# Sequence block with mLSTM, Hyena, MLP, modulated attention and expert retrieval

A Trainium2 kernel in Tile, and a series of changes to it. Each change is traced through the code, then its result is given.

The kernel processes 256 tokens of width 1024 in four scopes: `b1` (convolution, Hyena and mLSTM mixing), `b2` (an MLP with squared ReLU), `b3` (attention and window pooling) and `b4` (expert retrieval). Many weights stream by DMA into `raw` tiles, are split into a high and a low part in `whi` and `wlo`, and `mm3` adds three products into PSUM banks, many of them handed out in rotation by `bank()`. Beside this, `ada` loads 48 units of a modulation matrix into `rada` tiles; ScalarE scales each by `silc`, GpSimd adds it into one of six `mods` tiles, and `ada_sum` sums a tile over its partitions with a matmul against `ones`. Pools are opened and closed with the scopes, so later pools reuse the bytes of earlier ones. Semaphores and slot waits are derived from the reads and writes of each tile, and `tc.keep_in_program_order` pins single activations to their place in the code.

## The kernel

This version passes the check below. Parts that the changes do not touch are left out, as marked.

~~~python
import math
from contextlib import ExitStack
import numpy as np
import concourse.bass as bass
import concourse.tile as tile
from concourse import mybir
F32 = mybir.dt.float32
F32R = mybir.dt.float32r
I32 = mybir.dt.int32
U32 = mybir.dt.uint32
BF = mybir.dt.bfloat16
F16 = mybir.dt.float16
AF = mybir.ActivationFunctionType
OP = mybir.AluOpType
AX = mybir.AxisListType
S = 256
D = 1024
EPS = 1e-6
MAGIC = 12582912.0
RSQRT = (0.6758666038513184, 520012000.0, 1.6168338060379028, 2.0819191932678223, 1.9504718780517578)
NEG = -1e30
GATE = 32768.0
NBLK = 128
LEAD = 33
LAST = 3
SCRATCH = 44
_COLS = {}
# ... lines 28 to 36 left out
CHUNKS = (("conv", 10), ("mv", 2), ("mo", 2), ("wout", 4), ("w1", 16), ("w2", 16),
          ("qkvu", 8), ("wout2", 4), ("wq", 8))
def kernel_body(tc, A, out):
    nc = tc.nc
    V, SC, G, PE = nc.vector, nc.scalar, nc.gpsimd, nc.tensor
    PS = bass.MemoryType.PSUM
# ... lines 43 to 47 left out
    with ExitStack() as top:
        res = top.enter_context(tc.tile_pool(name="res", bufs=1))
        actp = top.enter_context(tc.tile_pool(name="actp", bufs=1))
        tiny = top.enter_context(tc.tile_pool(name="tiny", bufs=2))
        xstack = ExitStack()
        xp = xstack.enter_context(tc.tile_pool(name="xp", bufs=1))
        pacc = top.enter_context(tc.tile_pool(name="pacc", bufs=1, space=PS))
        rings = [3, 0, 0, 0]
        def cycle(i, names):
            rings[i] += 1
            return pacc.tile([128, 512], F32, name=names[rings[i] % len(names)])
        def bank():
            return cycle(1, [f"bank{i}" for i in range(rings[0])])
        def hbank():
            return cycle(2, ("acc0", "acc1"))
        def mbank():
            return cycle(3, ("acc2", "acc3", "bank3"))
        turn = [0]
        def aux():
            turn[0] += 1
            return pacc.tile([128, 512], F32, name=f"acc{turn[0] % 4}")
        x = [xp.tile([128, D], F32, name=f"x{t}") for t in range(2)]
        for t in range(2):
            nc.sync.dma_start(x[t], A["x"][t])
        cols = res.tile([128, colmap["all"][1]], F32, name="cols")
        nc.sync.dma_start(cols, A["cols"])
        cst = res.tile([128, 128], F32, name="cst")
        nc.sync.dma_start(cst, A["ident"])
        def col(name, i):
            a, _ = colmap[name]
            return cols[:, a + i:a + i + 1]
        ident = cst
        ones = res.tile([128, 128], F32, name="ones")
        V.memset(ones, 1.0)
        def rsqrt(dst, ss, n, scale):
            v = tiny.tile([128, 8], F32, name="rs_v")[:, :n]
            t = tiny.tile([128, 8], F32, name="rs_t")[:, :n]
# ... lines 85 to 87 left out
            def square():
                if n == 1:
                    V.scalar_tensor_tensor(t, dst, v, dst, op0=OP.mult, op1=OP.mult)
                else:
                    V.tensor_mul(t, dst, dst)
                    V.tensor_mul(t, t, v)
# ... lines 94 to 98 left out
        def sum_squares(src, scr):
            ss = tiny.tile([128, 3], F32, name="ss")
# ... lines 101 to 107 left out
        def row_rstd(src, scr):
            r = tiny.tile([128, 1], F32, name="rstd")
            rsqrt(r, sum_squares(src, scr), 1, 1.0 / D)
            return r
        def act_tile():
            act_tile.t = actp.tile([128, 8, 2, 256], F32R, name="act")
            return act_tile.t[:, :, 0, :], act_tile.t[:, :, 1, :]
# ... lines 115 to 124 left out
        def transposed_tile(src, t, hi, lo, scale, ks=range(8), reverse=False):
            ts = slice(t * 128, t * 128 + 128)
            for k0 in ks[::4]:
                p = bank()
                qs = {k: p[:, k % 4 * 128:k % 4 * 128 + 128] for k in range(k0, k0 + 4)}
                for k, q in qs.items():
                    PE.transpose(q, src[:, k * 128:k * 128 + 128], ident)
                for k, q in qs.items():
                    if reverse:
                        q = q[:, ::-1]
                    SC.activation(hi[:, k, ts], q, AF.Copy, scale=scale(k))
                    V.scalar_tensor_tensor(lo[:, k, ts], q, scale(k), hi[:, k, ts].bitcast(F32), op0=OP.mult,
                                           op1=OP.subtract)
        def bcast(name, t):
            a = A[name]
            nc.sync.dma_start(t, bass.AP(tensor=a.tensor, offset=a.offset, ap=[[0, 128], [1, a.shape[-1]]]))
            return t
        streams = ExitStack()
        raw = streams.enter_context(tc.tile_pool(name="raw", bufs=3, side="right"))
        whl = streams.enter_context(tc.tile_pool(name="whl", bufs=3, side="right"))
        more = ExitStack()
        whl2 = more.enter_context(tc.tile_pool(name="whl2", bufs=2, side="right"))
        ring = [0, [whl] * 3 + [whl2] * 2]
        rawring = [0, [raw] * 3]
        def load(name, i):
            pool = rawring[1][rawring[0] % len(rawring[1])]
            rawring[0] += 1
            r = pool.tile([128, 2048], F32, name="raw")
            nc.sync.dma_start(r, A["ws"][base[name] + i])
            return r
        def split(r, half, eng=V):
            pool = ring[1][ring[0] % len(ring[1])]
            ring[0] += 1
            h = pool.tile([128, 1024], F32R, name="whi")
            l = pool.tile([128, 1024], F32R, name="wlo")
            src = r[:, half * 1024:half * 1024 + 1024]
            SC.copy(h, src)
            eng.tensor_sub(l, src, h.bitcast(F32))
            return h, l
        def chunk(r, eng=(V, V)):
            hs = [split(r, 0, eng[0]), split(r, 1, eng[1])]
            def at(c, n):
                h, l = hs[c // 1024]
                c %= 1024
                return h[:, c:c + n], l[:, c:c + n]
            return at
        def mm3(o, lh, ll, rh, rl, start, stop):
            PE.matmul(o, ll, rh, start=start, stop=False)
            PE.matmul(o, lh, rl, start=False, stop=False)
            PE.matmul(o, lh, rh, start=False, stop=stop)
        def chan_pair(w, act):
            p, (hi, lo) = bank(), act
            for u in range(2):
                for k in range(8):
                    mm3(p[:, u * 256:u * 256 + 256], *w(k * 256 + u * 128, 128), hi[:, k, :], lo[:, k, :],
                        k == 0, k == 7)
            return p[:, :256], p[:, 256:]
        silc = xp.tile([128, 8], F32, name="silc")
        units = [0, 0]
        mods = {}
        g2keep = tc.dram_tile([128, D], F32, name="g2keep")
        def rada():
            units[1] += 1
            return ada.pools[units[1] % len(ada.pools)].tile([128, D], F32, name="rada")
        def ada(n):
            for _ in range(min(n, 48 - units[0])):
                v, k = divmod(units[0], 8)
                units[0] += 1
                if k == 0:
                    mods[v] = pm.tile([128, D], F32, name=f"mod{v}")
                    G.memset(mods[v], 0.0)
                    nc.sync.dma_start(mods[v][0:1, :], A["b_ada"][:, v * D:v * D + D])
                r = rada()
                nc.sync.dma_start(r, A["ada"][8 * v + k])
                tc.keep_in_program_order(SC.activation(r, r, AF.Copy, scale=silc[:, k:k + 1]))
                G.tensor_add(mods[v], mods[v], r)
        def ada_sum(v):
            m = mods[v]
            for n in range(2):
                p = bank()
                PE.matmul(p, ones, m[:, n * 512:n * 512 + 512], start=True, stop=True)
                SC.copy(m[:, n * 512:n * 512 + 512], p)
            if v in (1, 4):
                V.scalar_tensor_tensor(m, m, 1.0, bcast("norm1" if v == 1 else "norm2", rada()), op0=OP.add,
                                       op1=OP.mult)
        with ExitStack() as b1:
            p1 = b1.enter_context(tc.tile_pool(name="p1", bufs=1))
            s1 = b1.enter_context(tc.tile_pool(name="s1", bufs=2))
            yp = b1.enter_context(tc.tile_pool(name="yp", bufs=1))
            pas = ExitStack()
            pa = pas.enter_context(tc.tile_pool(name="pa", bufs=1))
            filt = ExitStack()
            p0 = filt.enter_context(tc.tile_pool(name="p0", bufs=1, side="right"))
            wgate = raw.tile([128, 2048], F32, name="raw")
            nc.sync.dma_start(wgate[:, :1024], A["wg"])
            hn = act_tile()
            scr = [p0.tile([128, D], F32, name=n) for n in ("ev", "od")]
# ... lines 222 to 225 left out
            g = p1.tile([128, 256], F32, name="g")
# ... lines 227 to 232 left out
            gf, ab, bc, cm, av = (p1.tile([64, 256], F32, name=n) for n in ("gf", "ab", "bc", "cm", "av"))
# ... lines 234 to 237 left out
            tc.keep_in_program_order(SC.activation(silc, cols[:, colmap["c"][0]:colmap["c"][1]], AF.Silu))
            V.scalar_tensor_tensor(gf, gf, 0.0, ab, op0=OP.min, op1=OP.subtract)
            G.memset(bc, 0.0)
            G.memset(cm, 0.0)
# ... lines 242 to 246 left out
            nm = p1.tile([64, 256], F32, name="ab")
            V.scalar_tensor_tensor(nm, bc, -1.0, cm, op0=OP.mult, op1=OP.subtract)
            V.tensor_scalar(cm, cm, -1.0, None, op0=OP.mult)
            aT = p1.tile([128, 2, 36], F32, name="aT")
            enm = p1.tile([128, 2, 36], F32, name="enm")
# ... lines 252 to 260 left out
            cv = {}
            tok = {}
            order = [("conv", j) for j in (4, 5, 0, 1, 2, 3)] + [("mv", 0), ("mv", 1)]
            order += [("conv", j) for j in range(6, 10)] + [("mo", 0), ("mo", 1)]
            ready = []
            def take(*which):
                for _ in range(2 - len(ready)):
                    if order:
                        ready.append((order[0], chunk(load(*order.pop(0)), (V, G))))
                at, w = ready.pop(0)
                assert at == which
                return w
            def conv_chunk(j):
                later = []
                w = take("conv", j)
                for u, p in enumerate(chan_pair(w, hn)):
                    i = 2 * j + u
                    first = pa.tile([128, 256], F32, name=f"cv{i}") if i < 8 else s1.tile([128, 256], F32, name="cvh")
                    SC.activation(first, p, AF.Identity, scale=col("cw1", i), bias=col("cb", i))
                    V.scalar_tensor_tensor(first[:, 1:], p[:, :255], col("cw0", i), first[:, 1:], op0=OP.mult,
                                           op1=OP.add)
                    if i < 8:
                        cv[i] = first
                        V.scalar_tensor_tensor(first[:, :255], p[:, 1:], col("cw2", i), first[:, :255], op0=OP.mult,
                                               op1=OP.add)
                        SC.activation(first, first, AF.Silu)
                        continue
                    r = s1.tile([128, 256], F32, name="cvr", bufs=4)
                    V.scalar_tensor_tensor(r[:, :128], p[:, 1:129], col("cw2", i), first[:, :128], op0=OP.mult,
                                           op1=OP.add)
                    V.scalar_tensor_tensor(r[:, 255:128:-1], p[:, 129:], col("cw2", i), first[:, 128:255],
                                           op0=OP.mult, op1=OP.add)
                    V.tensor_copy(r[:, 128:129], first[:, 255:])
                    grp, c = divmod(i - 8, 4)
                    if c == 0:
                        tok[grp] = p1.tile([128, 2, 512], F32, name=f"tok{grp}")
                    later.append((grp, c, r))
                def tokens():
                    q = bank()
                    for u, (grp, c, r) in enumerate(later):
                        for t in range(2):
                            PE.transpose(q[:, (2 * u + t) * 128:(2 * u + t) * 128 + 128], r[:, t * 128:t * 128 + 128],
                                         ident)
                    grp, c, _ = later[0]
                    SC.copy(tok[grp][:, :, c * 128:c * 128 + 256].rearrange("p t (u c) -> p u t c", u=2),
                            q.rearrange("p (u t c) -> p u t c", u=2, t=2))
                return tokens
            def tok_major(name, evac):
                ps = [bank(), bank()]
                for c in range(2):
                    w = take(name, c)
                    for kk in range(4):
                        k = 4 * c + kk
                        for t in range(2):
                            s = slice(t * 128, t * 128 + 128)
                            mm3(ps[t], hn[0][:, k, s], hn[1][:, k, s], *w(kk * 512, 512), k == 0, k == 7)
                    if c == 1:
                        for t in range(2):
                            evac(t, ps[t])
                    yield
            hyf = p0.tile([64, 256 + 64 * 3 + 2048], F32, name="hyf")
            nc.sync.dma_start(hyf, A["hyf"])
            tok4 = conv_chunk(4)
            masks = p0.tile([128, 256], F32, name="kk")
            nc.sync.dma_start(masks, A["masks"])
            identb = p1.tile([128, 128], BF, name="identb")
            G.tensor_copy(identb, ident)
            maskb = p1.tile([128, 256], BF, name="maskb")
# ... lines 329 to 331 left out
            def sine(i):
                p = hbank()[:64, :256]
                PE.matmul(p, hyf[:, 256 + 64 * i:320 + 64 * i], prev[0], start=True, stop=True)
                arg = p0.tile([64, 256], F32, name="arg")
                V.tensor_scalar(arg, p, col("fb", i)[:64], col("freq", i)[:64], op0=OP.add, op1=OP.mult)
                kk = p0.tile([128, 256], F32, name="kk")[:64]
# ... lines 338 to 340 left out
                V.scalar_tensor_tensor(arg, kk, -(2 * math.pi - 6.28125), arg, op0=OP.mult, op1=OP.add)
                V.tensor_scalar(arg, arg, 3.1415925, -3.1415925, op0=OP.min, op1=OP.max)
                nh = p0.tile([64, 256], F32, name="nh")
                SC.activation(nh, arg, AF.Sin)
                prev[0] = nh
            w4 = hyf[:, 448:]
            fdft = p0.tile([128, 512], F32, name="fdft")
            nc.sync.dma_start(fdft, A["fdft"])
            window = p0.tile([128, 1024], F32, name="window")
            nc.sync.dma_start(window, A["window"])
            dft = p1.tile([128, 1024], F32, name="dft")
            nc.sync.dma_start(dft, A["dft"])
            def filters(o):
                ev, od = (p0.tile([128, 2, 512], F32, name=n) for n in ("ev", "od"))
                for t in range(2):
# ... lines 356 to 359 left out
                    kf, kb = (p0.tile([128, 512], F32, name=n) for n in ("kf", "kb"))
# ... lines 361 to 363 left out
                    if t == 0:
                        nc.sync.dma_start(kb[0:1, :], A["filt_bias"][:, o * 512:o * 512 + 512])
                    V.tensor_add(ev[:, t], kf, kb)
                    V.tensor_sub(od[:, t], kf, kb)
                for i, src in enumerate((ev, od)):
# ... lines 369 to 372 left out
                    e = p0.tile([128, 512], F32, name="ek")
                    SC.copy(e, pe)
                    s0, s1_ = spec[o, 0, i], spec[o, 1, i] = [p1.tile([128, 512], F32, name=f"sp{o}{k}{i}")
                                                             for k in range(2)]
                    V.tensor_add(s0, e, po)
                    if i == 0:
                        V.tensor_sub(s1_, e, po)
                    else:
                        V.tensor_sub(s1_, po, e)
            sine(0)
# ... lines 383 to 394 left out
            filt.close()
            hy = ExitStack()
            pb_ = hy.enter_context(tc.tile_pool(name="pb", bufs=2, side="right"))
            def fold(z):
                sd = pb_.tile([128, 2, 512], F32, name="sd")
                V.tensor_add(sd[:, 0], z[:, 0], z[:, 1])
                V.tensor_sub(sd[:, 1], z[:, 0], z[:, 1])
                return sd
            def hyena(o, z):
                sd = fold(z)
                ab_ = pb_.tile([128, 2, 2, 512], F32, name="ab", bufs=1)
                for k in range(2):
                    up, um = hbank(), hbank()
                    PE.matmul(up, dft[:, k * 128:k * 128 + 128], sd[:, k], start=True, stop=True)
                    PE.matmul(um, dft[:, 256 + k * 128:384 + k * 128], sd[:, 1 - k], start=True, stop=True)
                    kc, ks = spec[o, k, 0], spec[o, k, 1]
                    for i, (ka, kb) in enumerate(((kc, ks), (ks, kc))):
                        t0, t1 = (pb_.tile([128, 512], F32, name=n) for n in ("t0", "t1"))
                        V.tensor_mul(t0, um, kb)
                        V.tensor_mul(t1, up, ka)
                        if i == 0:
                            V.tensor_add(ab_[:, k, 0], t1, t0)
                        else:
                            V.tensor_sub(ab_[:, k, 1], t0, t1)
                pA, pB = hbank(), hbank()
                for i, p in enumerate((pA, pB)):
                    for k in range(2):
                        m = 512 + (256 * (i ^ k)) + k * 128
                        PE.matmul(p, dft[:, m:m + 128], ab_[:, k, i ^ k], start=k == 0, stop=k == 1)
                yA = pb_.tile([128, 512], F32, name="yA", bufs=1)
                SC.copy(yA, pA)
                zz = pb_.tile([128, 2, 512], F32, name="sd")
                V.tensor_add(zz[:, 0], yA, pB)
                V.tensor_sub(zz[:, 1], yA, pB)
                return zz
            mv = [pa.tile([128, 4, 129], F32, name=f"mv{t}") for t in range(2)]
            mo = [pa.tile([128, 512], F32, name=f"mo{t}") for t in range(2)]
            for t in range(2):
                G.memset(mv[t][:, :, 128:], 1.0)
            for _ in tok_major("mv", lambda t, p: SC.copy(mv[t][:, :, :128], p.rearrange("p (h c) -> p h c", h=4))):
                pass
            blk = {(0, 0, 0): 0, (0, 0, 1): 128, (0, 1, 1): 256, (1, 0, 0): 0, (1, 1, 0): 128, (1, 1, 1): 256}
            yy = x
            def mlstm_weights(h):
                sp = mbank()
                for st in range(2):
                    PE.matmul(sp[:, st * 256:st * 256 + 256], cv[4 + h][:, st * 128:st * 128 + 128], cv[h],
                              start=True, stop=True)
                ws = []
                for d in range(2):
                    r = h + 32 * d
                    e = mbank()
                    sel = ident[:64, r:r + 1].to_broadcast([64, 128])
                    cols_of = ((0, 128, 0), (128, 384, 0)) if d else ((0, 256, 0), (256, 384, 128))
                    w = pa.tile([128, 384], F32, name="w", bufs=4)
                    for st, (a, b, t0) in enumerate(cols_of):
                        dg = 256 * st
                        PE.matmul(e[:, a:b], sel, cm[:, t0:t0 + b - a], start=True, stop=False)
                        PE.matmul(e[:, dg:dg + 128], identb, maskb[:, 128 * d:128 * d + 128], start=False, stop=True)
                        tc.keep_in_program_order(SC.activation(w[:, a:b], e[:, a:b], AF.Exp, bias=aT[:, st, r:r + 1]))
                        V.scalar_tensor_tensor(w[:, a:b], w[:, a:b], 128 ** -0.5,
                                               sp[:, st * 256 + t0:st * 256 + t0 + b - a], op0=OP.mult, op1=OP.mult)
                    ws.append(w)
                return ws
            def mlstm_heads(h, ws):
                hs = slice(h * 128, h * 128 + 128)
                for d in range(2):
                    r, w = h + 32 * d, ws[d]
                    nb = mbank()
                    for t in range(2):
                        st = [s for s in range(2) if (d, s, t) in blk]
                        for s in st:
                            c = blk[d, s, t]
                            PE.matmul(nb[:, t * 129:t * 129 + 129], w[:, c:c + 128], mv[s][:, h, :],
                                      start=s == st[0], stop=s == st[-1])
                    nv = nb[:, :258].rearrange("p (t c) -> p t c", t=2)
                    den = s1.tile([128, 2], F32, name="den")
                    SC.activation(den, nv[:, :, 128], AF.Abs)
                    V.tensor_max(den, den, enm[:, :, r])
                    V.reciprocal(den, den)
                    for t in range(2):
                        if d == 0:
                            SC.activation(yy[t][:, hs], nv[:, t, :128], AF.Copy, scale=den[:, t:t + 1])
                        else:
                            V.scalar_tensor_tensor(yy[t][:, hs], nv[:, t, :128], den[:, t:t + 1], yy[t][:, hs],
                                                   op0=OP.mult, op1=OP.add)
            tc.keep_in_program_order(SC.activation(enm, enm, AF.Exp))
            z = hyena(0, tok[0])
            w0 = mlstm_weights(0)
            tok6 = conv_chunk(6)
            mlstm_heads(0, w0)
            w1 = mlstm_weights(1)
            tok7 = conv_chunk(7)
            tok6()
            mlstm_heads(1, w1)
            w2 = mlstm_weights(2)
            tok8 = conv_chunk(8)
            tok7()
            V.tensor_mul(z, z, tok[1])
            z = hyena(1, z)
            mlstm_heads(2, w2)
            w3 = mlstm_weights(3)
            tok9 = conv_chunk(9)
            tok8()
            mlstm_heads(3, w3)
            gate = tok_major("mo", lambda t, p: SC.activation(mo[t], p, AF.Sigmoid))
            next(gate)
            tok9()
            for t in range(2):
                V.tensor_mul(z[:, t], z[:, t], tok[2][:, t])
                sq = pb_.tile([128, 512], F32, name="t0")
                SC.activation(sq, z[:, t], AF.Square)
                ss = s1.tile([128, 8], F32, name="hss")
                V.tensor_reduce(ss, sq.rearrange("p (g c) -> p g c", g=8), axis=AX.X, op=OP.add)
                rs = s1.tile([128, 8], F32, name="hrs")
                rsqrt(rs, ss, 8, 1.0 / 64)
                V.tensor_mul(yy[t][:, 512:].rearrange("p (h c) -> p h c", h=8),
                             z[:, t].rearrange("p (h c) -> p h c", h=8), rs[:, :, None].to_broadcast([128, 8, 64]))
            next(gate)
            yt_ = yp.tile([128, 8, 2, 256], F32R, name="yt")
            yt = (yt_[:, :, 0, :], yt_[:, :, 1, :])
            for t in range(2):
                transposed_tile(yy[t], t, *yt, lambda k: col("ynorm", k), range(4, 8), t == 1)
            for t in range(2):
                hm = yy[t][:, :512]
                V.tensor_mul(hm, hm, mo[t])
                sq = pb_.tile([128, 512], F32, name="t0")
                ss = s1.tile([128, 4], F32, name="gss")
# ... lines 523 to 525 left out
                rs = s1.tile([128, 4], F32, name="grs")
# ... lines 527 to 529 left out
                transposed_tile(yy[t], t, *yt, lambda k: col("ynorm", k), range(4))
            hy.close()
            pas.close()
            pe = b1.enter_context(tc.tile_pool(name="pe", bufs=1))
            for t in range(2):
                nc.sync.dma_start(x[t], A["x"][t])
            mid = ExitStack()
            pm = mid.enter_context(tc.tile_pool(name="pm", bufs=1, side="right"))
            xs = [pm.tile([128, D], F32, name=f"xs{t}") for t in range(2)]
            halves = [slice(n * 512, n * 512 + 512) for n in range(2)]
            def out_proj(name, act, order, late, eng=(V, V)):
                acc = [[pacc.tile([128, 512], F32, name=f"acc{2 * t + n}") for n in range(2)] for t in range(2)]
# ... lines 542 to 559 left out
            def sum_halves(src, keep=lambda ins: ins):
                ss = tiny.tile([128, 3], F32, name="ss")
                for n in range(2):
                    junk = pm.tile([128, 512], F32, name="junk", bufs=2)
                    keep(SC.activation(junk, src[n], AF.Square, accum_out=ss[:, n:n + 1]))
                V.tensor_add(ss[:, 2:3], ss[:, 0:1], ss[:, 1:2])
                return ss[:, 2:3]
            def residual(t, acc, gain, lacks=None):
                ss = sum_halves(acc)
                for n, s in enumerate(halves):
                    if lacks is None:
                        V.tensor_mul(xs[t][:, s], acc[n], gain[:, s])
                    else:
                        V.scalar_tensor_tensor(xs[t][:, s], acc[n], lacks[0], gain[:, s], op0=OP.mult, op1=OP.mult)
                r = tiny.tile([128, 1], F32, name="rstd")
                rsqrt(r, ss, 1, 1.0 / D if lacks is None else lacks[1])
                for s in halves:
                    V.scalar_tensor_tensor(x[t][:, s], xs[t][:, s], r, x[t][:, s], op0=OP.mult, op1=OP.add)
            def tok_pairs(ws, act, space):
                turned = {}
                for t in range(2):
                    ts = slice(t * 128, t * 128 + 128)
                    for j, w in enumerate(ws):
# ... lines 583 to 585 left out
                        turned[j, t] = space(256)
                        SC.copy(turned[j, t], p)
                pairs = []
                for j in range(len(ws)):
                    q = bank()
                    for t in range(2):
                        for u in range(2):
                            PE.transpose(q[:, u * 256 + t * 128:u * 256 + t * 128 + 128],
                                         turned[j, t][:, u * 128:u * 128 + 128], ident)
                    pairs.append((q[:, :256], q[:, 256:]))
                return pairs
            gain = bcast("norm_mix_post", pe.tile([128, D], F32, name="gain"))
# ... lines 598 to 600 left out
            hm = act_tile()
            for t in range(2):
                residual(t, acc[t], gain)
                transposed_tile(x[t], t, hm[0], hm[1], lambda k: col("mlp_pre", k))
        with ExitStack() as b2:
            p2 = b2.enter_context(tc.tile_pool(name="p2", bufs=1))
            raw2 = b2.enter_context(tc.tile_pool(name="raw2", bufs=2))
            rawring[1] = [raw] * 3 + [raw2] * 2
            s2 = b2.enter_context(tc.tile_pool(name="s2", bufs=2))
            ada.pools = [b2.enter_context(tc.tile_pool(name="ra", bufs=4))]
            gain = bcast("norm_mlp_post", p2.tile([128, D], F32, name="gain"))
            lacks = []
            def first_rms():
                for t in range(2):
                    r, k = (p2.tile([128, 1], F32, name=f"{n}{t}") for n in ("la", "lk"))
                    rsqrt(r, sum_halves([x[t][:, s] for s in halves], tc.keep_in_program_order), 1, 1.0 / D)
                    V.tensor_mul(r, r, r)
                    V.scalar_tensor_tensor(k, r, -RSQRT[0] / D, r, op0=OP.mult, op1=OP.mult)
                    lacks.append((r, k))
            def relu2(pair):
                hs = []
                for u, p in enumerate(pair):
                    rl = s2.tile([128, 256], F32, name="relu")
                    SC.activation(rl, p, AF.Relu)
                    V.scalar_tensor_tensor(rl, p, 0.0, rl, op0=OP.max, op1=OP.mult)
                    hh = s2.tile([128, 256], F32R, name=f"hh{u}")
                    hl = s2.tile([128, 256], F32R, name=f"hl{u}")
                    SC.copy(hh, rl)
                    V.tensor_sub(hl, rl, hh.bitcast(F32))
                    hs.append((hh, hl))
                return hs
            hs = [relu2(p) for p in tok_pairs([chunk(load("w1", c), (G, G)) for c in range(2)], hm,
                                               lambda n: s2.tile([128, n], F32, name="turned", bufs=4))]
            acc = [[pacc.tile([128, 512], F32, name=f"acc{2 * t + n}") for n in range(2)] for t in range(2)]
            def w2_part(c, w, kk, t):
                s = slice(t * 128, t * 128 + 128)
                for n in range(2):
                    mm3(acc[t][n], hs[c][kk][0][:, s], hs[c][kk][1][:, s], *w(kk * 1024 + n * 512, 512),
                        c == 0 and kk == 0, c == 15 and kk == 1)
            ws2 = {}
            for c in range(16):
                if c == 14:
                    hs.append(relu2(chan_pair(chunk(load("w1", 15)), hm)))
                ws2[c] = chunk(load("w2", c), (V, V) if c else (G, G))
                if 0 < c < 14:
                    hs.append(relu2(chan_pair(chunk(load("w1", c + 1)), hm)))
                if c < 14:
                    for kk in range(2):
                        for t in range(2):
                            w2_part(c, ws2[c], kk, t)
                else:
                    for kk in range(2):
                        w2_part(c, ws2[c], kk, 0)
                if c == 1:
                    first_rms()
                if 0 < c < 15:
                    ada(3)
                if c in (6, 9, 12):
                    ada_sum(c // 3 - 2)
            for c in (14, 15):
                for kk in range(2):
                    w2_part(c, ws2[c], kk, 1)
            def modulated(i, t, h):
                r = tiny.tile([128, 1], F32, name="rstd")
                rsqrt(r, sum_halves([x[t][:, s] for s in halves]), 1, 1.0 / D)
                ts = slice(t * 128, t * 128 + 128)
                for n, s in enumerate(halves):
                    V.scalar_tensor_tensor(xs[t][:, s], x[t][:, s], r, mods[3 * i + 1][:, s], op0=OP.mult, op1=OP.mult)
                    V.tensor_add(xs[t][:, s], xs[t][:, s], mods[3 * i][:, s])
                    p = bank()
                    for k in range(4):
                        PE.transpose(p[:, k * 128:k * 128 + 128], xs[t][:, n * 512 + k * 128:n * 512 + k * 128 + 128],
                                     ident)
                    p = p.rearrange("p (k t) -> p k t", k=4)
                    SC.copy(h[0][:, 4 * n:4 * n + 4, ts], p)
                    V.tensor_sub(h[1][:, 4 * n:4 * n + 4, ts], p, h[0][:, 4 * n:4 * n + 4, ts].bitcast(F32))
            hn = act_tile()
            for t in range(2):
                residual(t, acc[t], gain, lacks[t])
                if t == 0:
                    ada_sum(3)
                    ada_sum(4)
                modulated(0, t, hn)
        rawring[1] = [raw] * 3
        xkeep = [tc.dram_tile([128, D], F32, name=f"xkeep{t}") for t in range(2)]
        with ExitStack() as b3:
            p3 = b3.enter_context(tc.tile_pool(name="p3", bufs=1))
            s3 = b3.enter_context(tc.tile_pool(name="s3", bufs=2))
            ada.pools = [b3.enter_context(tc.tile_pool(name="ra", bufs=2))]
            dbias = p3.tile([128, 8, 384], F32, name="dbias")
            va = [p3.tile([128, 512], F32, name=f"va{t}") for t in range(2)]
            qk = [p3.tile([128, 256], F32, name=f"qk{i}") for i in range(8)]
            mt = [p3.tile([128, 8, 256], F32R, name="mt_" + n) for n in ("hi", "lo")]
            ps = [bank(), bank()]
            wv = [chunk(load("qkvu", 4 + c), (G, G)) for c in range(2)]
            for t in range(2):
                s = slice(t * 128, t * 128 + 128)
                for k in range(8):
                    mm3(ps[t], hn[0][:, k, s], hn[1][:, k, s], *wv[k // 4](k % 4 * 512, 512), k == 0, k == 7)
                SC.copy(va[t], ps[t])
            nc.sync.dma_start(dbias, A["dbias"])
            icnt = bcast("icnt", p3.tile([128, 1024], F32, name="icnt"))
            poolw = p3.tile([128, 4, 128], F32, name="poolw")
            nc.sync.dma_start(poolw, A["pool_w"])
            rings[0] = 2
            def among(names):
                turn[0] += 1
                return pacc.tile([128, 512], F32, name=names[turn[0] % len(names)])
# ... lines 709 to 718 left out
            def queries(j, eng):
                return halves_of(j, eng, lambda u, p: SC.copy(qk[2 * j + u], p))
            unit = {}
            def scores(t, hp, names):
                n = 128 * (t + 1)
                sp = [among(names) for _ in range(2)]
                sc = s3.tile([128, 2, 256], F32, name="sc", bufs=4)
                mx = s3.tile([128, 8], F32, name="mx", bufs=4)
# ... lines 727 to 741 left out
            def transposes(t, hp, names):
# ... lines 743 to 748 left out
                pT = s3.tile([128, 512], F32, name="pT")
                SC.copy(pT[:, :256 * n], tp[:, :256 * n])
                unit[t, hp] = pT
            def values(t, hp, po):
# ... lines 753 to 759 left out
            def mixed(t, a, po):
                v = po[:, t * 256:t * 256 + 256].rearrange("p (h t) -> p h t", h=2)
                o = [m[:, 2 * a:2 * a + 2, t * 128:t * 128 + 128] for m in mt]
                SC.copy(o[0], v)
                V.tensor_sub(o[1], v, o[0].bitcast(F32))
            md = {}
            def pooling(g, p):
                uu = s3.tile([128, 256], F32, name="uu")
                SC.copy(uu, p)
                cur = uu
                for lev in range(g + 1):
                    sh = 1 << lev
                    nx = s3.tile([128, 256], F32, name="win")
                    SC.copy(nx[:, :sh], cur[:, :sh])
                    G.tensor_add(nx[:, sh:], cur[:, sh:], cur[:, :256 - sh])
                    cur = nx
                md[g] = s3.tile([128, 256], F32, name="md")
                G.tensor_mul(md[g], cur, icnt[:, g * 256:g * 256 + 256])
                G.tensor_sub(md[g], md[g], uu)
            def pooled(g):
                if g % 2 == 0:
                    pooled.p = bank()
                p = pooled.p[:, g % 2 * 256:g % 2 * 256 + 256]
                PE.matmul(p, poolw[:, g, :], md[g], start=True, stop=True)
                SC.activation(mt[0][:, 4 + g, :], p, AF.Copy, scale=col("pool_scale", g))
                V.scalar_tensor_tensor(mt[1][:, 4 + g, :], p, col("pool_scale", g), mt[0][:, 4 + g, :].bitcast(F32),
                                       op0=OP.mult, op1=OP.subtract)
# ... lines 787 to 790 left out
            for j in range(2):
                fill += halves_of(6 + j, (V, G), lambda u, p, j=j: pooling(2 * j + u, p))
            names = {i: ("acc1", "acc2", "acc3", "bank2", "bank3")[0 if i < 8 else 3:] for i in range(16)}
            po = [pacc.tile([128, 512], F32, name="acc0"), None]
            parts = None
            todo = {i: [] for i in range(16)}
            for m in range(8):
                hp, t = divmod(m, 2)
                a, s1 = m // 4, m if m < 6 else m + 1
                todo[s1].append(lambda t=t, hp=hp, n=names[s1]: scores(t, hp, n))
                todo[s1 + 2].insert(0, lambda t=t, hp=hp, n=names[s1 + 2]: transposes(t, hp, n))
                todo[s1 + (3 if a == 0 else 4)].insert(0, lambda t=t, hp=hp, a=a: values(t, hp, po[a]))
                if hp % 2:
                    todo[s1 + (3 if a == 0 else 4)].insert(1, lambda t=t, a=a: mixed(t, a, po[a]))
            for g, i in enumerate((6, 7, 10, 11)):
                todo[i].append(lambda g=g: pooled(g))
            for i in range(16):
                if i < 8:
                    fill[i]()
                else:
                    if i == 8:
                        po[1] = bank()
                        parts = out_proj("wout2", mt, (2, 0, 3, 1), 2, (V, G))
                    acc = next(parts)
                for f in todo[i]:
                    f()
                if i < 6:
                    ada(1)
            ada_sum(5)
            nc.sync.dma_start(g2keep, mods[5])
            rings[0] = 4
            h = act_tile()
            for t in range(2):
                for n, s in enumerate(halves):
                    V.tensor_mul(xs[t][:, s], acc[t][n], mods[2][:, s])
                    V.tensor_add(x[t][:, s], x[t][:, s], xs[t][:, s])
                modulated(1, t, h)
            for t in range(2):
                nc.sync.dma_start(xkeep[t], x[t])
            hT = act_tile.t
        mid.close()
        xstack.close()
        with ExitStack() as b4:
            lp = b4.enter_context(tc.tile_pool(name="lp", bufs=1))
            wk = b4.enter_context(tc.tile_pool(name="wk", bufs=2))
            ex = b4.enter_context(tc.tile_pool(name="ex", bufs=4))
            exh = b4.enter_context(tc.tile_pool(name="exh", bufs=3))
            wt1 = lp.tile([128, SCRATCH, 256], F32, name="wt1")
            IJ = lp.tile([128, 2, 256], F16, name="IJ")
            GP = lp.tile([128, 2, 256], F16, name="GP")
            iotaj = lp.tile([128, 128, 4], F16, name="iotaj")
# ... lines 842 to 844 left out
            def scratch(n, dtype=F32):
                v = room[0][:, room[1]:room[1] + n]
                room[1] += n
                assert room[1] <= SCRATCH * 256
                return v if dtype is F32 else v.bitcast(dtype)
            iota16 = scratch(128, BF).rearrange("p (a s) -> p a s", a=16)
            G.iota(iota16, pattern=[[1, 16], [0, 16]], base=0, channel_multiplier=0,
                   allow_small_or_imprecise_dtypes=True)
            skT = scratch(256).rearrange("p (u n) -> p u n", u=2)
            nc.sync.dma_start(skT, A["subkeys"])
            key_scores = [scratch(2048).rearrange("p (c n) -> p c n", c=16) for _ in range(2)]
            qts = [scratch(256) for _ in range(4)]
            def against_keys(j, pair):
                for u, p in enumerate(pair):
                    SC.copy(qts[(2 * j + u) % 4], p)
                def products():
                    for u in range(2):
# ... lines 862 to 869 left out
            def stream(name, i, eng):
                r = ex.tile([128, D], F32, name="exr")
                nc.sync.dma_start(r, blocks[name][i])
                h = exh.tile([128, D], F32R, name="exh")
                SC.copy(h, r)
                l = exh.tile([128, D], F32R, name="exl")
# ... lines 876 to 887 left out
            wt0 = b4.enter_context(tc.tile_pool(name="wtp", bufs=1)).tile([128, NBLK - SCRATCH, 256], F32, name="wt0")
            wts = ((wt0, 0, NBLK - SCRATCH), (wt1, NBLK - SCRATCH, NBLK))
            def block(i):
                return wt0[:, i, :] if i < NBLK - SCRATCH else wt1[:, i - NBLK + SCRATCH, :]
# ... lines 892 to 962 left out
            def gate_parts(t0, src):
                V.tensor_copy(GP[:, 0, t0:t0 + 128], src)
                V.tensor_sub(gt, src, GP[:, 0, t0:t0 + 128])
                V.tensor_copy(GP[:, 1, t0:t0 + 128], gt)
            gps = ExitStack()
            gp = gps.enter_context(tc.tile_pool(name="gp", bufs=2, side="right"))
            def expert_in(i, eng, n):
# ... lines 970 to 977 left out
                if n:
                    f = wk.tile([128, 256], F32, name="f")[:, :n]
                    SC.activation(f, p[:, :n], AF.Gelu)
                    V.tensor_mul(w[:, :n], w[:, :n], f)
            def scatter(t0, n):
                oij = gp.tile([128, 2, 128, 4], F16, name="oij")
                og = gp.tile([128, 2, 128, 4], F16, name="og")
# ... lines 985 to 1014 left out
            fin_p = b4.enter_context(tc.tile_pool(name="fin", bufs=1, side="right"))
            fin = bcast("final_g", fin_p.tile([128, D], F32, name="fin"))
            g2 = fin_p.tile([128, D], F32, name="g2")
            nc.sync.dma_start(g2, g2keep)
            xt = [fin_p.tile([128, D], F32, name=f"xt{t}") for t in range(2)]
# ... lines 1020 to 1023 left out
            y = [[pacc.tile([128, 512], F32, name=f"acc{2 * a + n}") for n in range(2)] for a in range(2)]
            def gated(i):
                h, l = stream("v", i, V)
                w = ws[:, i % 8]
                SC.copy(w[:, 0], block(i))
                V.tensor_sub(w[:, 1], block(i), w[:, 0].bitcast(F32))
                return h, l, w
            def add_up(i, parts, t, n):
                h, l, w = parts
                ts, s = slice(t * 128, t * 128 + 128), slice(n * 512, n * 512 + 512)
                mm3(y[t][n], w[:, 0, ts], w[:, 1, ts], h[:, s], l[:, s], i == 0, i == NBLK - 1)
# ... lines 1035 to 1044 left out
            for t in range(2):
                o = ex.tile([128, D], F32, name="exr")
# ... lines 1047 to 1052 left out
                r = tiny.tile([128, 1], F32, name="rstd")
# ... lines 1054 to 1094 left out
def kernel(**inputs):
    import concourse.bacc as _bacc
    from concourse.bass_utils import run_bass_kernel_spmd as _run
    I = {k: np.asarray(v) for k, v in inputs.items()}
    f = np.float32
    def kcols(w, c0, n):
        return w[:, c0:c0 + n].reshape(8, 128, n).transpose(1, 0, 2)
    def krows(w, kk):
        n = w.shape[0] // (128 * kk)
        return list(w.reshape(n, kk, 128, w.shape[1]).transpose(0, 2, 1, 3))
# ... lines 1105 to 1150 left out
    args = {k: nc.dram_tensor("in_" + k, v.shape, mybir.dt.from_np(v.dtype), kind="ExternalInput").ap()
            for k, v in arrays.items()}
    out = nc.dram_tensor("out_0_dram", (1, 256, 1024), F32, kind="ExternalOutput").ap()
# ... lines 1154 to 1158 left out
~~~

## The check

Each version is built for the chip and then run in the instruction-level simulator with its race detector on. The run must end, and the outputs must be finite and agree with the reference within bounds. A version can fail by a data race (a PSUM bank conflict among them), a semaphore race, a deadlock, NaN or inf, wrong values, a read of memory that it has not written, or a refusal by the build. The simulator fills memory that was never written with NaN and refuses most reads of bytes that still belong to an earlier tile. Tile gives a tile its slot at its first write; tiles of one tag take their slots in the order in which the code first writes them, while other ready work may be reordered; a deadlock over slots is found when the kernel is built.

## Change 1, to the kernel above

~~~diff
--- before.py
+++ after.py
@@ -607,7 +607,7 @@
             raw2 = b2.enter_context(tc.tile_pool(name="raw2", bufs=2))
             rawring[1] = [raw] * 3 + [raw2] * 2
             s2 = b2.enter_context(tc.tile_pool(name="s2", bufs=2))
-            ada.pools = [b2.enter_context(tc.tile_pool(name="ra", bufs=4))]
+            ada.pools = [b2.enter_context(tc.tile_pool(name="ra", bufs=6))]
             gain = bcast("norm_mlp_post", p2.tile([128, D], F32, name="gain"))
             lacks = []
             def first_rms():
~~~

The change raises the slot count of the `ra` pool that serves the `rada` tiles in the `b2` block from four to six. Two things are to be checked: whether all pools open together with `p2`, `raw2` and `s2` fit in SBUF with two more 4 KiB slots per partition, and whether each `rada` slot is rewritten only after the last reader of its earlier tile.

Per partition, the printed tiles open in `b2` take: `act` 16 KiB, `x0` and `x1` 8, `gain` 4, `raw2` 16, `s2` 14 (`relu` 2, the four `hh` and `hl` names 8, `turned` 4), and on the right side `raw` 24, `whl` 24, `whl2` 16 and `pm` 36. Six `rada` slots are 24 KiB, and `cst` with `ones` 1. The sum is 183 KiB. The Trainium skill (SBUF — State Buffer) gives about 208 KiB usable, so 25 KiB, or 6,400 fp32 columns, remain for `cols` and tiles of at most eight columns. In `b1`, with `pa` and `p0` open together, the printed tiles already take about 205 KiB and the kernel passes, so `cols` is far narrower than that. The pools fit.

A `rada` tile is written by `nc.sync.dma_start(r, A["ada"][8 * v + k])`, scaled in place by `SC.activation` and read last by `G.tensor_add(mods[v], mods[v], r)`. The seventh tile's load waits for the first tile's release, which needs that tile's own load, scale and add and no later `rada` tile. The `bcast` tile in `ada_sum` is released by its one reader, `V.scalar_tensor_tensor`. No slot is rewritten early, and no wait points forward.

Verdict: it passes the check.

Result: the version passed the check.

## Change 2, on top of change 1

~~~diff
--- before.py
+++ after.py
@@ -187,17 +187,20 @@
             units[1] += 1
             return ada.pools[units[1] % len(ada.pools)].tile([128, D], F32, name="rada")
         def ada(n):
-            for _ in range(min(n, 48 - units[0])):
-                v, k = divmod(units[0], 8)
-                units[0] += 1
+            for v, k, r in ada.loaded:
                 if k == 0:
                     mods[v] = pm.tile([128, D], F32, name=f"mod{v}")
                     G.memset(mods[v], 0.0)
                     nc.sync.dma_start(mods[v][0:1, :], A["b_ada"][:, v * D:v * D + D])
-                r = rada()
-                nc.sync.dma_start(r, A["ada"][8 * v + k])
                 tc.keep_in_program_order(SC.activation(r, r, AF.Copy, scale=silc[:, k:k + 1]))
                 G.tensor_add(mods[v], mods[v], r)
+            ada.loaded = []
+            for _ in range(min(n, 48 - units[0])):
+                r = rada()
+                nc.sync.dma_start(r, A["ada"][units[0]])
+                ada.loaded.append((*divmod(units[0], 8), r))
+                units[0] += 1
+        ada.loaded = []
         def ada_sum(v):
             m = mods[v]
             for n in range(2):
@@ -653,8 +656,7 @@
                         w2_part(c, ws2[c], kk, 0)
                 if c == 1:
                     first_rms()
-                if 0 < c < 15:
-                    ada(3)
+                ada(3 if c < 15 else 0)
                 if c in (6, 9, 12):
                     ada_sum(c // 3 - 2)
             for c in (14, 15):
@@ -814,7 +816,7 @@
                     acc = next(parts)
                 for f in todo[i]:
                     f()
-                if i < 6:
+                if i in (0, 3, 6, 9):
                     ada(1)
             ada_sum(5)
             nc.sync.dma_start(g2keep, mods[5])
~~~

The change makes `ada` scale and add the tiles that its previous call loaded, then load the next ones into `ada.loaded`, and it moves the calls to match. Two things are to be checked: whether every tile in `ada.loaded` is consumed before its `ra` pool closes, and whether all eight units of each `mods[v]` are added before `ada_sum(v)` runs.

The `b2` loop calls `ada(3)` for `c` 0 to 14, which loads 45 units, and `ada(0)` at `c == 15`, which adds the last three and loads none. `ada.loaded` is empty when `b2` closes. In `b3` the calls at `i` 0, 3 and 6 load units 45, 46 and 47. Each is added by the next call, the last at `i == 9`, where `min(n, 48 - units[0])` is 0. Both `ra` pools close with every tile read.

After the call at `c`, 3c units have been added. `ada_sum(0)` at `c == 6` needs 8 and finds 18; `ada_sum(1)` at 9 needs 16 and finds 27; `ada_sum(2)` at 12 needs 24 and finds 36. The tail calls `ada_sum(3)` and `ada_sum(4)` with 45 added, against 32 and 40. `ada_sum(5)` follows the `b3` loop, when all 48 are in. The matmul in `ada_sum` reads the tile that `G.tensor_add` wrote, so that dependency orders them. Three pending tiles and one `bcast` tile fit in six slots.

Verdict: it passes the check.

Result: the version passed the check.

## Change 3, on top of change 2

~~~diff
--- before.py
+++ after.py
@@ -610,7 +610,7 @@
             raw2 = b2.enter_context(tc.tile_pool(name="raw2", bufs=2))
             rawring[1] = [raw] * 3 + [raw2] * 2
             s2 = b2.enter_context(tc.tile_pool(name="s2", bufs=2))
-            ada.pools = [b2.enter_context(tc.tile_pool(name="ra", bufs=6))]
+            ada.pools = [b2.enter_context(tc.tile_pool(name="ra", bufs=4))]
             gain = bcast("norm_mlp_post", p2.tile([128, D], F32, name="gain"))
             lacks = []
             def first_rms():
~~~

The change lowers the slot count of the `ra` pool in the `b2` block from six to four, with `ada` still loading its tiles one call ahead. Two things are to be checked: whether a `rada` tile waiting for a slot never blocks the instructions that free one, and whether the `bcast` tile in `ada_sum` obtains a slot while three tiles sit in `ada.loaded`.

Each `ada(3)` call after the one at `c == 0` first issues the scale and the add of the three tiles in `ada.loaded`, and then takes three new tiles. With four slots, the first new load can use the fourth slot, and the other two wait for two old tiles to be released. An old tile is released by its `G.tensor_add`, which needs its own load, its `SC.activation` and `mods[v]`. All of these stand earlier in the code than the waiting load, and `mods[v]` has its own slot in `pm`. Every wait points backwards, so none can block the instruction that frees its slot.

`ada_sum(1)` runs at `c == 9`, after `ada(3)` has put three tiles into `ada.loaded`. They hold three slots, and the `bcast` tile takes the fourth once the previous three have been added. Its reader `V.scalar_tensor_tensor` needs `mods[1]`, units 8 to 15, and 27 units are in by then, so it does not need the three pending tiles. `ada_sum(4)` follows `ada(0)` at `c == 15`, when `ada.loaded` is empty.

Verdict: it passes the check.

Result: the version passed the check.

## Change 4, on top of change 2

~~~diff
--- before.py
+++ after.py
@@ -189,7 +189,7 @@
         def ada(n):
             for v, k, r in ada.loaded:
                 if k == 0:
-                    mods[v] = pm.tile([128, D], F32, name=f"mod{v}")
+                    mods[v] = (pm if v else xp).tile([128, D], F32, name=f"mod{v}")
                     G.memset(mods[v], 0.0)
                     nc.sync.dma_start(mods[v][0:1, :], A["b_ada"][:, v * D:v * D + D])
                 tc.keep_in_program_order(SC.activation(r, r, AF.Copy, scale=silc[:, k:k + 1]))
@@ -296,7 +296,7 @@
                     V.tensor_copy(r[:, 128:129], first[:, 255:])
                     grp, c = divmod(i - 8, 4)
                     if c == 0:
-                        tok[grp] = p1.tile([128, 2, 512], F32, name=f"tok{grp}")
+                        tok[grp] = p1.tile([128, 2, 512], F32, name=f"tok{grp % 2}")
                     later.append((grp, c, r))
                 def tokens():
                     q = bank()
@@ -398,6 +398,8 @@
             filt.close()
             hy = ExitStack()
             pb_ = hy.enter_context(tc.tile_pool(name="pb", bufs=2, side="right"))
+            ada.pools = [hy.enter_context(tc.tile_pool(name="ra", bufs=2, side="right"))]
+            ada(1)
             def fold(z):
                 sd = pb_.tile([128, 2, 512], F32, name="sd")
                 V.tensor_add(sd[:, 0], z[:, 0], z[:, 1])
@@ -485,9 +487,11 @@
             z = hyena(0, tok[0])
             w0 = mlstm_weights(0)
             tok6 = conv_chunk(6)
+            ada(2)
             mlstm_heads(0, w0)
             w1 = mlstm_weights(1)
             tok7 = conv_chunk(7)
+            ada(2)
             tok6()
             mlstm_heads(1, w1)
             w2 = mlstm_weights(2)
@@ -514,6 +518,7 @@
                 V.tensor_mul(yy[t][:, 512:].rearrange("p (h c) -> p h c", h=8),
                              z[:, t].rearrange("p (h c) -> p h c", h=8), rs[:, :, None].to_broadcast([128, 8, 64]))
             next(gate)
+            ada(0)
             yt_ = yp.tile([128, 8, 2, 256], F32R, name="yt")
             yt = (yt_[:, :, 0, :], yt_[:, :, 1, :])
             for t in range(2):
@@ -604,11 +609,14 @@
             hm = act_tile()
             for t in range(2):
                 residual(t, acc[t], gain)
+                if t == 0:
+                    ada_sum(0)
                 transposed_tile(x[t], t, hm[0], hm[1], lambda k: col("mlp_pre", k))
         with ExitStack() as b2:
             p2 = b2.enter_context(tc.tile_pool(name="p2", bufs=1))
             raw2 = b2.enter_context(tc.tile_pool(name="raw2", bufs=2))
             rawring[1] = [raw] * 3 + [raw2] * 2
+            ring[1] = [whl] * 3 + [whl2] * 2 + [b2.enter_context(tc.tile_pool(name="whl3", bufs=2))] * 2
             s2 = b2.enter_context(tc.tile_pool(name="s2", bufs=2))
             ada.pools = [b2.enter_context(tc.tile_pool(name="ra", bufs=6))]
             gain = bcast("norm_mlp_post", p2.tile([128, D], F32, name="gain"))
@@ -657,8 +665,8 @@
                 if c == 1:
                     first_rms()
                 ada(3 if c < 15 else 0)
-                if c in (6, 9, 12):
-                    ada_sum(c // 3 - 2)
+                if c in (7, 10):
+                    ada_sum(c // 3 - 1)
             for c in (14, 15):
                 for kk in range(2):
                     w2_part(c, ws2[c], kk, 1)
@@ -684,11 +692,11 @@
                     ada_sum(4)
                 modulated(0, t, hn)
         rawring[1] = [raw] * 3
+        ring[1] = [whl] * 3 + [whl2] * 2
         xkeep = [tc.dram_tile([128, D], F32, name=f"xkeep{t}") for t in range(2)]
         with ExitStack() as b3:
             p3 = b3.enter_context(tc.tile_pool(name="p3", bufs=1))
             s3 = b3.enter_context(tc.tile_pool(name="s3", bufs=2))
-            ada.pools = [b3.enter_context(tc.tile_pool(name="ra", bufs=2))]
             dbias = p3.tile([128, 8, 384], F32, name="dbias")
             va = [p3.tile([128, 512], F32, name=f"va{t}") for t in range(2)]
             qk = [p3.tile([128, 256], F32, name=f"qk{i}") for i in range(8)]
@@ -766,18 +774,18 @@
                 V.tensor_sub(o[1], v, o[0].bitcast(F32))
             md = {}
             def pooling(g, p):
-                uu = s3.tile([128, 256], F32, name="uu")
-                SC.copy(uu, p)
+                uu = s3.tile([128, 272], F32, name="uu")
+                G.memset(uu[:, :16], 0.0)
+                SC.copy(uu[:, 16:], p)
                 cur = uu
                 for lev in range(g + 1):
                     sh = 1 << lev
-                    nx = s3.tile([128, 256], F32, name="win")
-                    SC.copy(nx[:, :sh], cur[:, :sh])
-                    G.tensor_add(nx[:, sh:], cur[:, sh:], cur[:, :256 - sh])
+                    nx = s3.tile([128, 272], F32, name="win")
+                    G.tensor_add(nx[:, 2 * sh - 1:], cur[:, 2 * sh - 1:], cur[:, sh - 1:272 - sh])
                     cur = nx
                 md[g] = s3.tile([128, 256], F32, name="md")
-                G.tensor_mul(md[g], cur, icnt[:, g * 256:g * 256 + 256])
-                G.tensor_sub(md[g], md[g], uu)
+                G.tensor_mul(md[g], cur[:, 16:], icnt[:, g * 256:g * 256 + 256])
+                G.tensor_sub(md[g], md[g], uu[:, 16:])
             def pooled(g):
                 if g % 2 == 0:
                     pooled.p = bank()
@@ -816,8 +824,6 @@
                     acc = next(parts)
                 for f in todo[i]:
                     f()
-                if i in (0, 3, 6, 9):
-                    ada(1)
             ada_sum(5)
             nc.sync.dma_start(g2keep, mods[5])
             rings[0] = 4
~~~

The change starts `ada` inside `b1`, moves `mods[0]` to `xp`, shares `tok` slots, adds `whl3`, runs `ada_sum(0)` earlier and zero-pads `pooling`. Two things are to be checked: whether each `win` column read in `pooling` was written and holds the right window sum, and whether all eight units of `mods[0]` are added before `ada_sum(0)` runs.

`G.memset(uu[:, :16], 0.0)` and `SC.copy(uu[:, 16:], p)` write all 272 columns of `uu`. With `sh` 1, 2, 4 and 8 the add writes `nx` from column 1, 3, 7 and 15, and reads `cur` from column 0, 1, 3 and 7 upwards, each written by the step before. `cur[:, 16:]` is therefore always written, and holds the sum over 2, 4, 8 or 16 columns with zeros ahead of the first token. This place holds.

In `b1` the calls are `ada(1)`, `ada(2)`, `ada(2)` and `ada(0)`. They load units 0, 1 to 2 and 3 to 4, so five units have been added when `ada_sum(0)` runs beside `residual`. That call replaces `mods[0]` by its sum over the partitions. Units 5, 6 and 7 are loaded at `c == 0` and added at `c == 1`, after the sum. Each partition then gains only its own row of those three units, and `c in (7, 10)` sums `mods[1]` and `mods[2]` only. `modulated(0, t, hn)` adds this `mods[0]` to every token, so the output values are wrong.

Verdict: it gives wrong values.

Result: the version gave wrong values.

~~~text
output 0 (1, 256, 1024): relative error 2.939e-02 (under 2e-2 is asked for); farthest at (0, 46, 455): -5.477872371673584 for -6.027140140533447
~~~

## Change 5, on top of change 2

~~~diff
--- before.py
+++ after.py
@@ -610,7 +610,7 @@
             raw2 = b2.enter_context(tc.tile_pool(name="raw2", bufs=2))
             rawring[1] = [raw] * 3 + [raw2] * 2
             s2 = b2.enter_context(tc.tile_pool(name="s2", bufs=2))
-            ada.pools = [b2.enter_context(tc.tile_pool(name="ra", bufs=6))]
+            ada.pools = [b2.enter_context(tc.tile_pool(name="ra", bufs=4))]
             gain = bcast("norm_mlp_post", p2.tile([128, D], F32, name="gain"))
             lacks = []
             def first_rms():
@@ -656,7 +656,8 @@
                         w2_part(c, ws2[c], kk, 0)
                 if c == 1:
                     first_rms()
-                ada(3 if c < 15 else 0)
+                if 0 < c < 15:
+                    ada(3)
                 if c in (6, 9, 12):
                     ada_sum(c // 3 - 2)
             for c in (14, 15):
~~~

The change lowers the `ra` pool in `b2` to four slots and calls `ada(3)` only for `c` from 1 to 14. Two things are to be checked: whether every tile in `ada.loaded` is consumed while the `ra` pool it came from is open, and whether `mods[4]` and `mods[5]` hold all eight units when `ada_sum` reads them.

The calls at `c` 1 to 14 load 42 units and add 39, so units 39, 40 and 41 are still in `ada.loaded` when `b2` closes. They are read by `ada(1)` at `i == 0` in `b3`. The old `ra` began about 34 KiB into the space of `b2` (`gain` 4, `raw2` 16, `s2` 14). `p3` starts at the same place with 46 KiB, so it needs bytes that these tiles hold.

`SC.copy(va[t], ps[t])` writes into `p3` and waits for their release, which needs their `SC.activation` and `G.tensor_add`. `tc.keep_in_program_order` keeps that activation behind the `Exp` of `scores(0, 0)`, which needs `qk` tiles that are in `p3` too. The circle is closed. `ps` keeps two banks, `bank1` among them, so of `bank0` and `bank1`, the only names after `rings[0] = 2`, at least one stays full and the next `mm3`, `whi` and `raw` tiles wait. Units 42 and 43 fill the new two-slot `ra`, and unit 44 waits.

`mods[4]` also lacks unit 39 at `ada_sum(4)`, and `mods[5]` gets only units 40 to 44. The build stops before any value is computed.

Verdict: it deadlocks.

Result: the version deadlocked.

~~~text
DeadlockException: Deadlock detected!
Tile rada_4656 (needed by I-4657, InstDMACopy from kernel.py::200) is waiting for a slot of tag 'rada' (without tag= or offset=, a tile's tag is its name) of pool 'ra' (bufs=2); all of that tag's slots are held by rada_4316, rada_4462.
Tile bank1_4144 (needed by I-4145, InstMatmult from kernel.py::172) is waiting for a slot of tag 'bank1' (without tag= or offset=, a tile's tag is its name) of pool 'pacc' (bufs=1); all of that tag's slots are held by bank1_4057.
Tile whi_4263 (needed by I-4265, InstTensorCopy from kernel.py::161) is waiting for a slot of tag 'whi' (without tag= or offset=, a tile's tag is its name) of pool 'whl' (bufs=3); all of that tag's slots are held by whi_4136, whi_4140, whi_4197.
[cut]
~~~

## Change 6, on top of change 2

~~~diff
--- before.py
+++ after.py
@@ -189,7 +189,7 @@
         def ada(n):
             for v, k, r in ada.loaded:
                 if k == 0:
-                    mods[v] = pm.tile([128, D], F32, name=f"mod{v}")
+                    mods[v] = (pm if v else xp).tile([128, D], F32, name=f"mod{v}")
                     G.memset(mods[v], 0.0)
                     nc.sync.dma_start(mods[v][0:1, :], A["b_ada"][:, v * D:v * D + D])
                 tc.keep_in_program_order(SC.activation(r, r, AF.Copy, scale=silc[:, k:k + 1]))
@@ -296,7 +296,7 @@
                     V.tensor_copy(r[:, 128:129], first[:, 255:])
                     grp, c = divmod(i - 8, 4)
                     if c == 0:
-                        tok[grp] = p1.tile([128, 2, 512], F32, name=f"tok{grp}")
+                        tok[grp] = p1.tile([128, 2, 512], F32, name=f"tok{grp % 2}")
                     later.append((grp, c, r))
                 def tokens():
                     q = bank()
@@ -398,6 +398,8 @@
             filt.close()
             hy = ExitStack()
             pb_ = hy.enter_context(tc.tile_pool(name="pb", bufs=2, side="right"))
+            ada.pools = [hy.enter_context(tc.tile_pool(name="ra", bufs=2, side="right"))]
+            ada(1)
             def fold(z):
                 sd = pb_.tile([128, 2, 512], F32, name="sd")
                 V.tensor_add(sd[:, 0], z[:, 0], z[:, 1])
@@ -485,13 +487,16 @@
             z = hyena(0, tok[0])
             w0 = mlstm_weights(0)
             tok6 = conv_chunk(6)
+            ada(2)
             mlstm_heads(0, w0)
             w1 = mlstm_weights(1)
             tok7 = conv_chunk(7)
+            ada(2)
             tok6()
             mlstm_heads(1, w1)
             w2 = mlstm_weights(2)
             tok8 = conv_chunk(8)
+            ada(2)
             tok7()
             V.tensor_mul(z, z, tok[1])
             z = hyena(1, z)
@@ -604,6 +609,8 @@
             hm = act_tile()
             for t in range(2):
                 residual(t, acc[t], gain)
+                if t == 0:
+                    ada_sum(0)
                 transposed_tile(x[t], t, hm[0], hm[1], lambda k: col("mlp_pre", k))
         with ExitStack() as b2:
             p2 = b2.enter_context(tc.tile_pool(name="p2", bufs=1))
@@ -657,8 +664,8 @@
                 if c == 1:
                     first_rms()
                 ada(3 if c < 15 else 0)
-                if c in (6, 9, 12):
-                    ada_sum(c // 3 - 2)
+                if c in (7, 10):
+                    ada_sum(c // 3 - 1)
             for c in (14, 15):
                 for kk in range(2):
                     w2_part(c, ws2[c], kk, 1)
@@ -688,7 +695,6 @@
         with ExitStack() as b3:
             p3 = b3.enter_context(tc.tile_pool(name="p3", bufs=1))
             s3 = b3.enter_context(tc.tile_pool(name="s3", bufs=2))
-            ada.pools = [b3.enter_context(tc.tile_pool(name="ra", bufs=2))]
             dbias = p3.tile([128, 8, 384], F32, name="dbias")
             va = [p3.tile([128, 512], F32, name=f"va{t}") for t in range(2)]
             qk = [p3.tile([128, 256], F32, name=f"qk{i}") for i in range(8)]
@@ -766,18 +772,18 @@
                 V.tensor_sub(o[1], v, o[0].bitcast(F32))
             md = {}
             def pooling(g, p):
-                uu = s3.tile([128, 256], F32, name="uu")
-                SC.copy(uu, p)
+                uu = s3.tile([128, 272], F32, name="uu")
+                G.memset(uu[:, :16], 0.0)
+                SC.copy(uu[:, 16:], p)
                 cur = uu
                 for lev in range(g + 1):
                     sh = 1 << lev
-                    nx = s3.tile([128, 256], F32, name="win")
-                    SC.copy(nx[:, :sh], cur[:, :sh])
-                    G.tensor_add(nx[:, sh:], cur[:, sh:], cur[:, :256 - sh])
+                    nx = s3.tile([128, 272], F32, name="win")
+                    G.tensor_add(nx[:, 2 * sh - 1:], cur[:, 2 * sh - 1:], cur[:, sh - 1:272 - sh])
                     cur = nx
                 md[g] = s3.tile([128, 256], F32, name="md")
-                G.tensor_mul(md[g], cur, icnt[:, g * 256:g * 256 + 256])
-                G.tensor_sub(md[g], md[g], uu)
+                G.tensor_mul(md[g], cur[:, 16:], icnt[:, g * 256:g * 256 + 256])
+                G.tensor_sub(md[g], md[g], uu[:, 16:])
             def pooled(g):
                 if g % 2 == 0:
                     pooled.p = bank()
@@ -816,8 +822,6 @@
                     acc = next(parts)
                 for f in todo[i]:
                     f()
-                if i in (0, 3, 6, 9):
-                    ada(1)
             ada_sum(5)
             nc.sync.dma_start(g2keep, mods[5])
             rings[0] = 4
~~~

The change issues four `ada` calls inside `b1` from a pool in `hy`, moves `mods[0]` to `xp`, shares `tok` slots, runs `ada_sum(0)` earlier and zero-pads `pooling`. Two things are to be checked: whether the tiles left in `ada.loaded` are consumed before `hy.close()`, and whether `mods[0]` holds all eight units when `ada_sum(0)` runs.

`ada(1)` and three `ada(2)` calls load seven units and add five, so units 5 and 6 are still in `ada.loaded` at `hy.close()`. The next call is `ada(3)` at `c == 0` in `b2`. On the right side `pb` takes 26 KiB (`sd` 8, `ab` 8, `t0` and `t1` 8, `yA` 2), with the 8 KiB `ra` beyond it. `pm` is then opened in the same place with 32 KiB (`xs` 8, five `mods` 20, `junk` 4) and reaches into the held slots.

`residual` writes `junk` by `SC.activation`, in `pm`, so it waits for units 5 and 6 to be released. Their scale at `c == 0` is held by `tc.keep_in_program_order` behind the `SC.copy` that splits the second half of `w2` chunk 0, and that copy waits for a `whi` slot that is not freed until `hm` is filled, after `residual`. The circle is closed. `hm` is never filled, so the two `w1` chunks of `tok_pairs` keep four of the five `whi` slots in `whl` and `whl2`. The first half of `w2` chunk 0 takes the fifth, its second half waits, and the `raw` and `raw2` slots fill behind it.

`mods[0]` also holds only five units at `ada_sum(0)`, but the build stops first.

Verdict: it deadlocks.

Result: the version deadlocked.

~~~text
DeadlockException: Deadlock detected!
Tile raw_2463 (needed by I-2464, InstDMACopy from kernel.py::153) is waiting for a slot of tag 'raw' (without tag= or offset=, a tile's tag is its name) of pool 'raw' (bufs=3); all of that tag's slots are held by raw_2140, raw_2184, raw_2194.
Tile whi_2186 (needed by I-2188, InstTensorCopy from kernel.py::161) is waiting for a slot of tag 'whi' (without tag= or offset=, a tile's tag is its name) of pool 'whl2' (bufs=2); all of that tag's slots are held by whi_1976, whi_1982.
Tile whi_2146 (needed by I-2148, InstTensorCopy from kernel.py::161) is waiting for a slot of tag 'whi' (without tag= or offset=, a tile's tag is its name) of pool 'whl' (bufs=3); all of that tag's slots are held by whi_1972, whi_1986, whi_2142.
[cut]
~~~

## Change 7, on top of change 2

~~~diff
--- before.py
+++ after.py
@@ -189,7 +189,7 @@
         def ada(n):
             for v, k, r in ada.loaded:
                 if k == 0:
-                    mods[v] = pm.tile([128, D], F32, name=f"mod{v}")
+                    mods[v] = (pm if v else xp).tile([128, D], F32, name=f"mod{v}")
                     G.memset(mods[v], 0.0)
                     nc.sync.dma_start(mods[v][0:1, :], A["b_ada"][:, v * D:v * D + D])
                 tc.keep_in_program_order(SC.activation(r, r, AF.Copy, scale=silc[:, k:k + 1]))
@@ -296,7 +296,7 @@
                     V.tensor_copy(r[:, 128:129], first[:, 255:])
                     grp, c = divmod(i - 8, 4)
                     if c == 0:
-                        tok[grp] = p1.tile([128, 2, 512], F32, name=f"tok{grp}")
+                        tok[grp] = p1.tile([128, 2, 512], F32, name=f"tok{grp % 2}")
                     later.append((grp, c, r))
                 def tokens():
                     q = bank()
@@ -398,6 +398,8 @@
             filt.close()
             hy = ExitStack()
             pb_ = hy.enter_context(tc.tile_pool(name="pb", bufs=2, side="right"))
+            ada.pools = [hy.enter_context(tc.tile_pool(name="ra", bufs=2, side="right"))]
+            ada(1)
             def fold(z):
                 sd = pb_.tile([128, 2, 512], F32, name="sd")
                 V.tensor_add(sd[:, 0], z[:, 0], z[:, 1])
@@ -485,19 +487,23 @@
             z = hyena(0, tok[0])
             w0 = mlstm_weights(0)
             tok6 = conv_chunk(6)
+            ada(2)
             mlstm_heads(0, w0)
             w1 = mlstm_weights(1)
             tok7 = conv_chunk(7)
+            ada(2)
             tok6()
             mlstm_heads(1, w1)
             w2 = mlstm_weights(2)
             tok8 = conv_chunk(8)
+            ada(2)
             tok7()
             V.tensor_mul(z, z, tok[1])
             z = hyena(1, z)
             mlstm_heads(2, w2)
             w3 = mlstm_weights(3)
             tok9 = conv_chunk(9)
+            ada(1)
             tok8()
             mlstm_heads(3, w3)
             gate = tok_major("mo", lambda t, p: SC.activation(mo[t], p, AF.Sigmoid))
@@ -514,6 +520,7 @@
                 V.tensor_mul(yy[t][:, 512:].rearrange("p (h c) -> p h c", h=8),
                              z[:, t].rearrange("p (h c) -> p h c", h=8), rs[:, :, None].to_broadcast([128, 8, 64]))
             next(gate)
+            ada(0)
             yt_ = yp.tile([128, 8, 2, 256], F32R, name="yt")
             yt = (yt_[:, :, 0, :], yt_[:, :, 1, :])
             for t in range(2):
@@ -610,7 +617,7 @@
             raw2 = b2.enter_context(tc.tile_pool(name="raw2", bufs=2))
             rawring[1] = [raw] * 3 + [raw2] * 2
             s2 = b2.enter_context(tc.tile_pool(name="s2", bufs=2))
-            ada.pools = [b2.enter_context(tc.tile_pool(name="ra", bufs=6))]
+            ada.pools = [b2.enter_context(tc.tile_pool(name="ra", bufs=4))]
             gain = bcast("norm_mlp_post", p2.tile([128, D], F32, name="gain"))
             lacks = []
             def first_rms():
@@ -657,8 +664,8 @@
                 if c == 1:
                     first_rms()
                 ada(3 if c < 15 else 0)
-                if c in (6, 9, 12):
-                    ada_sum(c // 3 - 2)
+                if c in (7, 10):
+                    ada_sum(c // 3 - 1)
             for c in (14, 15):
                 for kk in range(2):
                     w2_part(c, ws2[c], kk, 1)
@@ -684,11 +691,11 @@
                     ada_sum(4)
                 modulated(0, t, hn)
         rawring[1] = [raw] * 3
+        ring[1] = [whl] * 3 + [whl2] * 2
         xkeep = [tc.dram_tile([128, D], F32, name=f"xkeep{t}") for t in range(2)]
         with ExitStack() as b3:
             p3 = b3.enter_context(tc.tile_pool(name="p3", bufs=1))
             s3 = b3.enter_context(tc.tile_pool(name="s3", bufs=2))
-            ada.pools = [b3.enter_context(tc.tile_pool(name="ra", bufs=2))]
             dbias = p3.tile([128, 8, 384], F32, name="dbias")
             va = [p3.tile([128, 512], F32, name=f"va{t}") for t in range(2)]
             qk = [p3.tile([128, 256], F32, name=f"qk{i}") for i in range(8)]
@@ -766,18 +773,18 @@
                 V.tensor_sub(o[1], v, o[0].bitcast(F32))
             md = {}
             def pooling(g, p):
-                uu = s3.tile([128, 256], F32, name="uu")
-                SC.copy(uu, p)
+                uu = s3.tile([128, 272], F32, name="uu")
+                G.memset(uu[:, :16], 0.0)
+                SC.copy(uu[:, 16:], p)
                 cur = uu
                 for lev in range(g + 1):
                     sh = 1 << lev
-                    nx = s3.tile([128, 256], F32, name="win")
-                    SC.copy(nx[:, :sh], cur[:, :sh])
-                    G.tensor_add(nx[:, sh:], cur[:, sh:], cur[:, :256 - sh])
+                    nx = s3.tile([128, 272], F32, name="win")
+                    G.tensor_add(nx[:, 2 * sh - 1:], cur[:, 2 * sh - 1:], cur[:, sh - 1:272 - sh])
                     cur = nx
                 md[g] = s3.tile([128, 256], F32, name="md")
-                G.tensor_mul(md[g], cur, icnt[:, g * 256:g * 256 + 256])
-                G.tensor_sub(md[g], md[g], uu)
+                G.tensor_mul(md[g], cur[:, 16:], icnt[:, g * 256:g * 256 + 256])
+                G.tensor_sub(md[g], md[g], uu[:, 16:])
             def pooled(g):
                 if g % 2 == 0:
                     pooled.p = bank()
@@ -816,8 +823,6 @@
                     acc = next(parts)
                 for f in todo[i]:
                     f()
-                if i in (0, 3, 6, 9):
-                    ada(1)
             ada_sum(5)
             nc.sync.dma_start(g2keep, mods[5])
             rings[0] = 4
~~~

The change runs the eight units of `mods[0]` inside `b1`, moves that tile to `xp`, shares `tok` slots, cuts the `b2` `ra` pool to four and zero-pads `pooling`. Two things are to be checked: whether `ada.loaded` is drained before `hy.close()` with `mods[0]` complete at `ada_sum(0)`, and whether `tok[2]` is written only after the last read of `tok[0]`.

In `b1` the calls `ada(1)`, three `ada(2)`, `ada(1)` and `ada(0)` load units 0 to 7 and add all eight, and `ada(0)` stands before `hy.close()`, so `ada.loaded` is drained. The sums are another matter. The replaced line ran `ada_sum(c // 3 - 2)` at `c` 6, 9 and 12, for `mods[0]`, `mods[1]` and `mods[2]`. The new line runs `ada_sum(c // 3 - 1)` at 7 and 10, which is `ada_sum(1)` and `ada_sum(2)`. The remaining calls are `ada_sum(3)`, `ada_sum(4)` and `ada_sum(5)`. No line calls `ada_sum(0)`.

`mods[0]` therefore never goes through the `ones` matmul. Partition p keeps only its own row's share of the products, and only partition 0 has the `b_ada` row. `modulated(0, t, hn)` adds this to `xs[t]`, so each token gets a different, partial shift.

`tok[2]` shares the `tok0` slot with `tok[0]`, whose last reads are the two VectorE instructions of `fold` in `hyena(0, tok[0])`. `tok8()` writes it first, after that release, so this place holds. The unsummed shift makes the output values wrong.

Verdict: it gives wrong values.

Result: the version gave wrong values.

~~~text
output 0 (1, 256, 1024): relative error 5.020e-02 (under 2e-2 is asked for); farthest at (0, 240, 646): 0.7547857165336609 for 1.6480368375778198
~~~
